# A change to a kernel

A Trainium2 kernel in raw Bass. Each change is traced through the code before it is run; then its result is given, and at the end why.

## The inputs

From the reference program:

~~~python
D_MODEL = 2048
BATCH = 1
SEQ = 256
DEPTH = 2
MIX_WIDTH = D_MODEL
SWA_WIDTH = MIX_WIDTH // 2
DN_WIDTH = MIX_WIDTH - SWA_WIDTH
HEAD_DIM = 64
N_Q_HEADS = SWA_WIDTH // HEAD_DIM
KV_GROUP = 8
N_KV_HEADS = N_Q_HEADS // KV_GROUP
WINDOW = 128
BLOCK = 128
ROPE_THETA = 10000.0
DN_HEAD_DIM = 128
DN_HEADS = DN_WIDTH // DN_HEAD_DIM
CONV_WIDTH = 4
CHUNK = 64
N_EXPERTS = 16
N_GROUPS = 4
EXPERTS_PER_GROUP = N_EXPERTS // N_GROUPS
TOP_K = 2
D_EXPERT = D_MODEL // 4
ALPHA = (2 * DEPTH) ** 0.25
BETA_INIT = (8 * DEPTH) ** -0.25
LN_EPS = 1e-5
RMS_EPS = 1e-6
SWA_KV_DIM = N_KV_HEADS * HEAD_DIM
DN_QKV_DIM = 3 * DN_WIDTH
PROJ_SIZES = (SWA_WIDTH, SWA_KV_DIM, SWA_KV_DIM, DN_QKV_DIM, DN_WIDTH, DN_HEADS, DN_HEADS)
PROJ_DIM = sum(PROJ_SIZES)
kernel_name = "hymba_swa_sink_gdn_grouped_moe_deepnorm"
_drawn_inputs = setup_inputs
def setup_inputs(seed: int = 0) -> dict:
    key = jax.random.key(seed)
    ks = jax.random.split(key, 20)
    f32 = jnp.float32
    def nrm(k, shape, scale):
        return jax.random.normal(k, shape, f32) * scale
    x = nrm(ks[0], (BATCH, SEQ, D_MODEL), 1.0)
    positions = jnp.broadcast_to(jnp.arange(SEQ, dtype=jnp.int32), (BATCH, SEQ))
    w_in = nrm(ks[1], (DEPTH, D_MODEL, PROJ_DIM), D_MODEL ** -0.5)
    attn_sinks = nrm(ks[2], (DEPTH, N_Q_HEADS), 0.5)
    conv_w = nrm(ks[3], (DEPTH, CONV_WIDTH, DN_QKV_DIM), CONV_WIDTH ** -0.5)
    a_log = jnp.log(jax.random.uniform(ks[4], (DEPTH, DN_HEADS), f32, 1.0, 16.0))
    dt = jnp.exp(jax.random.uniform(ks[5], (DEPTH, DN_HEADS), f32, math.log(1e-3), math.log(1e-1)))
    dt_bias = dt + jnp.log(-jnp.expm1(-dt))
    dn_norm_w = 1.0 + nrm(ks[6], (DEPTH, DN_HEAD_DIM), 0.02)
    w_out = nrm(ks[7], (DEPTH, MIX_WIDTH, D_MODEL), MIX_WIDTH ** -0.5 * BETA_INIT)
    ln1_g = 1.0 + nrm(ks[8], (DEPTH, D_MODEL), 0.02)
    ln1_b = nrm(ks[9], (DEPTH, D_MODEL), 0.02)
    router_w = nrm(ks[10], (D_MODEL, N_EXPERTS), D_MODEL ** -0.5)
    router_bias = nrm(ks[11], (N_EXPERTS,), 0.01)
    w_gate = nrm(ks[12], (DEPTH, N_EXPERTS, D_MODEL, D_EXPERT), D_MODEL ** -0.5)
    w_up = nrm(ks[13], (DEPTH, N_EXPERTS, D_MODEL, D_EXPERT), D_MODEL ** -0.5)
    w_down = nrm(ks[14], (DEPTH, N_EXPERTS, D_EXPERT, D_MODEL), D_EXPERT ** -0.5 * BETA_INIT)
    ln2_g = 1.0 + nrm(ks[15], (DEPTH, D_MODEL), 0.02)
    ln2_b = nrm(ks[16], (DEPTH, D_MODEL), 0.02)
    return {"x": x, "positions": positions, "w_in": w_in, "attn_sinks": attn_sinks,
            "conv_w": conv_w, "a_log": a_log, "dt_bias": dt_bias, "dn_norm_w": dn_norm_w,
            "w_out": w_out, "ln1_g": ln1_g, "ln1_b": ln1_b, "router_w": router_w,
            "router_bias": router_bias, "w_gate": w_gate, "w_up": w_up, "w_down": w_down,
            "ln2_g": ln2_g, "ln2_b": ln2_b}
def setup_inputs(seed=0):
    import zlib
    import numpy as np
    out = dict(_drawn_inputs(seed))
    spreads = {}
    factors = {'attn_sinks': 4.108, 'dn_norm_w': 3.969}
    for name, (base, spread) in spreads.items():
        noise = np.random.default_rng([zlib.crc32(name.encode()), seed]).standard_normal(out[name].shape)
        drawn = base * np.exp(spread * noise) if base else spread * noise
        out[name] = jnp.asarray(drawn.astype(out[name].dtype))
    for name, factor in factors.items():
        out[name] = (out[name] * factor).astype(out[name].dtype)
    return out
~~~

## The kernel

This version passes the check below. Parts that the changes do not touch are left out, as marked.

~~~python
from contextlib import ExitStack
import numpy as np
import concourse.bass as bass
from concourse import mybir
F32 = mybir.dt.float32
F32R = mybir.dt.float32r
I32 = mybir.dt.int32
ACT = mybir.ActivationFunctionType
ALU = mybir.AluOpType
AX = mybir.AxisListType
P = 128
WINDOW = 128
HEAD_DIM = 64
# ... lines 14 to 17 left out
SLOTS = 64
RING = 6
SIN_LIMIT = 3.1415925
class Signal:
    def __init__(self, sem, per):
        self.sem, self.per = sem, per
    def at(self, turn, n):
        return turn * self.per + n
class Steps:
    def __init__(self, eng, counted, turn):
        self.eng, self.counted, self.turn, self.n = eng, counted, turn, 0
    def do(self, ins):
        self.n += 1
        return ins.then_inc(self.counted.sem, 1)
    def sync(self):
        self.eng.wait_ge(self.counted.sem, self.counted.at(self.turn, self.n))
# ... lines 34 to 36 left out
    def close(self):
        if self.counted.per != self.n:
            raise ValueError(f"{self.counted.sem.name} takes {self.n} steps a turn, not {self.counted.per}")
# ... lines 40 to 44 left out
def trunk(nc, x_in, positions, w_in, attn_sinks, conv_w, a_log, dt_bias, dn_norm_w, w_out, ln1_g, ln1_b,
          router_w, router_bias, w_gate, w_up, w_down, ln2_g, ln2_b, out):
    depth, D, proj_dim = w_in.shape
    T = x_in.shape[1]
    NT = T // P
    KC = D // P
    n_q = attn_sinks.shape[1]
    q_dim = n_q * HEAD_DIM
# ... lines 53 to 56 left out
    n_kv = kv_dim // HEAD_DIM
    n_exp = router_w.shape[1]
# ... lines 59 to 61 left out
    EXTRA = 2 * T // SLOTS
    TURNS = n_exp + EXTRA
    assert n_exp % 2 == 0 and EXTRA % 2 == 0
    ALPHA = float((2 * depth) ** 0.25)
    HALF = n_dn // 2
    PANEL = 512
    PIECE = 4 * PANEL
    assert (T, NT, KC, HALF * P, FC) == (2 * P, 2, 16, PANEL, 4) and n_kv == 2 and dk == P
# ... lines 70 to 79 left out
    MIX_PIECES = 4 * (N_IN + N_OUT)
# ... lines 81 to 87 left out
    DOWN_ORDER = [1, 2, 3, 0]
    NORM_BANKS = [4, 6, 7, 5]
# ... lines 90 to 96 stand in the diff
    LEVELS = P.bit_length() - 1
    N_FLAGS = 3 * n_exp
    AB_AT, TAPS_AT, COLS_AT = T, T + 64, T + 64 + 12 * n_dn
    assert COLS_AT + 2 * depth * KC <= PANEL
    ctx = ExitStack()
    with ctx:
        def sb(name, shape, dt=F32):
            return ctx.enter_context(nc.sbuf_tensor(name, shape, dt))
        def signal(name, per):
            return Signal(ctx.enter_context(nc.semaphore(name)), per)
        ring = sb("ring", [P, RING, PIECE])
        x_nat = sb("x_nat", [P, NT, D])
        x_t = sb("x_t", [P, KC * T])
        xT = x_t[:, :].rearrange("p (c t) -> p c t", c=KC)
        mix_acc = sb("mix_acc", [P, KC * T])
        mixT = mix_acc[:, :].rearrange("p (c t) -> p c t", c=KC)
        acc = mix_acc[:, :].rearrange("p (t d) -> p t d", t=NT)
        region_a = sb("region_a", [P, 7168])
        region_a_at = nc.sbuf_base - 4 * 7168
        probs = region_a[:, 0:6144].rearrange("p (h k) -> p h k", h=n_q)
        def dn_mat(i):
            return region_a[:, i * 1024:(i + 1) * 1024].rearrange("p (t h c) -> p t h c", t=NT, h=HALF)
# ... lines 119 to 122 left out
        def dn_blocks(at):
            return region_a[:, at:at + 512].rearrange("p (t h c) -> p t h c", t=NT, h=HALF)
        inv_c, invt_c, masked = dn_blocks(3072), dn_blocks(3584), dn_blocks(5120)
        act_n = region_a[:, 0:PANEL]
        hid_n = region_a[:, PANEL:2 * PANEL]
        hid_t = region_a[:, 2 * PANEL:3 * PANEL].rearrange("p (f s) -> p f s", f=FC)
# ... lines 129 to 134 left out
        region_b = sb("region_b", [P, 6144])
        qkv_t = region_b[:, :].rearrange("p (f w h t) -> p f w h t", f=2, w=3, h=HALF)
        region_cd = sb("region_cd", [P, 2 * NT * q_dim])
        region_c = region_cd[:, 0:NT * q_dim]
        q_rot = region_c[:, :].rearrange("p (t n) -> p t n", t=NT)
        z_act = q_rot
        region_d = region_cd[:, NT * q_dim:]
        q_t = region_d[:, :].rearrange("p (c t) -> p c t", t=T)
        o_nat = region_d[:, :].rearrange("p (t n) -> p t n", t=NT)
        ln_par = region_cd[:, 0:2 * D].rearrange("p (g d) -> p g d", g=2)
        slot_gate = sb("slot_gate", [P, 1])
# ... lines 146 to 155 stand in the diff
        conv_y = conv_sq[:, 0:2 * PANEL].rearrange("p (a c) -> p a c", a=2)
        square = conv_sq[:, 2 * PANEL:].rearrange("p (a c) -> p a c", a=2)
        prob_t = sb("prob_t", [P, 4, 3 * P])
        prob_flat = prob_t[:, :, :].rearrange("p a c -> p (a c)")
        xg_half = [region_a[:, 6144:7168], prob_flat[:, 0:1024]]
        w_ab = prob_flat[:, 0:KC * 32].rearrange("p (k n) -> p k n", k=KC)
        ab_part = prob_flat[:, KC * 32:KC * 32 + T]
        logit_part = prob_flat[:, 0:2 * P].rearrange("p (t s) -> p t s", t=NT)
        pick2 = prob_flat[:, 1024:1024 + 2 * P].rearrange("p (t s) -> p t s", t=NT)
        v_beta = v_rot[:, :].rearrange("p (t h c) -> p t h c", t=NT, h=HALF)
# ... lines 166 to 181 left out
        level_full = region_a[:, 0:LEVELS * P].rearrange("p (v c) -> p v c", v=LEVELS)
        pair_full = region_a[:, LEVELS * P:(LEVELS + 1) * P]
        win_mask = sb("win_mask", [P, 3 * P])
        slot_id = sb("slot_id", [P, P])
        before = sb("before", [P, EPG, EPG])
        flag_exp = sb("flag_exp", [P, N_FLAGS])
        flag_off = sb("flag_off", [P, N_FLAGS])
        extra_id = sb("extra_id", [P, EXTRA])
        iota_i = sb("iota_i", [P, P], I32)
        inv_freq = sb("inv_freq", [P, HEAD_DIM // 2])
        cos_t = sb("cos_t", [P, NT, HEAD_DIM // 2])
        sin_t = sb("sin_t", [P, NT, HEAD_DIM // 2])
        ang = v_rot[:, 0:4 * NT * HEAD_DIM // 2].rearrange("p (a t f) -> p a t f", a=4, t=NT)
# ... lines 195 to 201 left out
        w_rout = sb("w_rout", [P, KC, 32])
# ... lines 203 to 224 left out
        ln2_cols = sb("ln2_cols", [P, 2, depth, KC])
        ln2_rows = region_b[0:2 * depth * KC, 0:P]
        ln_s = sb("ln_s", [P, 3, NT])
        r = sb("r", [P, 10, NT, n_exp])
        cmp_a = sb("cmp_a", [P, NT * N_GROUPS, EPG, EPG])
        cmp_b = sb("cmp_b", [P, NT * N_GROUPS, EPG, EPG])
# ... lines 231 to 237 stand in the diff
        ext = sb("ext", [P, 3, EXTRA])
        slot_of = sb("slot_of", [P, NT, TURNS + 2])
# ... lines 240 to 245 left out
        extra_e = sb("extra_e", [P, EXTRA], I32)
# ... lines 247 to 252 left out
        rope_act = signal("rope_act", 0)
        rope_dve = signal("rope_dve", 0)
# ... lines 255 to 261 stand in the diff
        taps_done = signal("taps_done", 1)
        ln1_loaded = signal("ln1_loaded", 32)
# ... lines 264 to 335 left out
        acc_ready = signal("acc_ready", 1)
# ... lines 337 to 343 left out
        route_ready = signal("route_ready", 1)
# ... lines 345 to 352 left out
        gateup_done = signal("gateup_done", 2)
# ... lines 354 to 360 left out
        down_done = signal("down_done", 4)
# ... lines 362 to 366 left out
        w_gate_v = w_gate.rearrange("l e (p j k) f -> (l e) p j (k f)", p=P, k=4)
        w_up_v = w_up.rearrange("l e (p j k) f -> (l e) p j (k f)", p=P, k=4)
# ... lines 369 to 385 stand in the diff
            s = Steps(pool, pool_steps, 0)
# ... lines 387 to 392 left out
            for i in range(HEAD_DIM // 2):
                f = np.float32(1.0) / np.power(np.float32(ROPE_THETA), np.float32(2 * i / HEAD_DIM))
# ... lines 395 to 453 left out
            s.link(pool.iota(iota_i[:, 0:N_FLAGS], pattern=[[0, 3], [1, n_exp]], base=0, channel_multiplier=0))
            s.link(pool.tensor_copy(flag_exp[:, :], iota_i[:, 0:N_FLAGS]))
            s.link(pool.iota(iota_i[:, 0:EXTRA], pattern=[[1, EXTRA]], base=1, channel_multiplier=0))
            s.link(pool.tensor_copy(extra_id[:, :], iota_i[:, 0:EXTRA]))
# ... lines 458 to 460 left out
        def _(sp):
            with nc.allow_non_contiguous_dma(reason="256 positions, one for each token's partition"):
                sp.dma_start(pos_i[:, :], positions.rearrange("b (t p) -> p (b t)", p=P)).then_inc(pos_loaded.sem, 16)
            for t in range(NT):
                sp.dma_start(x_nat[:, t, :], x_in[0, t * P:(t + 1) * P, :]).then_inc(x_loaded[t].sem, 16)
            for w, a in enumerate((ln2_g, ln2_b)):
                sp.dma_start(ln2_rows[w * depth * KC:(w + 1) * depth * KC, :], a.rearrange("l (k p) -> (l k) p", p=P))\
                    .then_inc(cols_loaded.sem, 16)
            sp.wait_ge(consts.sem, 1)
# ... lines 470 to 477 stand in the diff
                if src.shape[-1] != PANEL:
                    dst = dst[:, :, 0:src.shape[-1]]
                sp.dma_start(dst, src).then_inc(landed[n % RING].sem, 16)
            def expert_piece(n, experts, home):
                le = experts[n % 2]
                if n < 16:
                    w = (w_gate_v, w_up_v)[n // 8]
                    src = w[bass.ds(le, 1), :, n % 8 // 2, :].rearrange("a p f -> (a p) f")
                else:
                    src = w_down_v[bass.ds(le, 1), :, (n - 16) // 2, :].rearrange("a p d -> (a p) d")
# ... lines 488 to 516 stand in the diff
                first = sp.snap(l * (MIX_PIECES - 1) + pairs0 * PAIR_COUNTED) if l else 0
                def row(a):
                    return a[bass.ds(l, 1)].rearrange("a n -> (a n)").partition_broadcast(P)
                for n, (i, j) in enumerate(ORDER):
                    if i < N_IN:
                        kind, c0 = IN_PANELS[i]
                        width = 2 * kv_dim if kind == "kv" else PANEL
                        load(n, first, w_in_v[bass.ds(l, 1), :, 4 * j:4 * j + 4, c0:c0 + width]
                             .rearrange("a p k n -> (a p) k n"))
                    else:
                        c0 = (i - N_IN) * PANEL
                        load(n, first, w_out_v[bass.ds(l, 1), :, 4 * j:4 * j + 4, c0:c0 + PANEL]
# ... lines 529 to 542 left out
                    if i == N_IN + 3:
                        early = (l * n_exp, l * n_exp + 1)
                        if j == 0:
                            sp.wait_ge(to_done.sem, to_done.at(l, 4))
                            sp.dma_start(ln1_par[:, 0, :], row(ln1_g)).then_inc(ln1_loaded.sem, 16)
# ... lines 548 to 558 stand in the diff
                more = sp.value_load(extra_n[0:1, bass.ds(l, 1)], min_val=0, max_val=EXTRA // 2)
                with sp.If(more > 0):
                    with sp.Fori(0, more) as j:
                        e0 = sp.value_load(extra_e[0:1, bass.ds(j * 2, 1)], min_val=0, max_val=n_exp - 1)
# ... lines 563 to 569 stand in the diff
                for side in range(2):
                    cols = slice(side * D // 2, (side + 1) * D // 2)
                    sp.wait_ge(final_ready.sem, 2 * t + side + 1)
                    sp.dma_start(out[0, t * P:(t + 1) * P, cols], x_nat[:, t, cols]).then_inc(stored.sem, 16)
            sp.wait_ge(stored.sem, 16 * 2 * NT)
        @block.tensor
        def _(pe):
            pe.wait_ge(consts.sem, 1)
            def transposes(g, src, dst):
                for j in range(4):
                    last = pe.transpose(dst[:, j * P:(j + 1) * P], src(j), ident[:, :])
                return last
# ... lines 582 to 584 left out
            def turn_x(g, rnd, dst):
                t, c = g // 4, 4 * (g % 4)
                transposes(g, lambda j: x_nat[:, t, (c + j) * P:(c + j + 1) * P], dst).then_inc(xt_done.sem, 1)
            for l in range(depth):
                pairs0 = pairs1 if l else 0
                uses = pe.snap(l * MIX_USES + pairs0 * 2) if l else 0
                def arrived(n, before_):
                    pe.wait_ge(landed[n % RING].sem, (before_ + (n // RING + 1)) * 16)
# ... lines 593 to 598 left out
                def k_step(i, k, tiles=(0, 1)):
# ... lines 600 to 613 left out
                    if kk == 0 and tiles[0] == 0:
                        arrived(n, uses)
# ... lines 616 to 618 left out
                    def settle(m):
                        if kk == 0 and owed[0]:
                            m.then_inc(ring_free.sem, owed[0])
                            owed[0] = 0
                    if kind == "dn":
                        for c in range(4):
                            m = pe.matmul(b[c // 2][:, (c % 2) * T:(c % 2 + 1) * T],
                                          w[:, kk, c * P:(c + 1) * P], xT[:, k, :],
                                          start=(k == 0 and c % 2 == 0), stop=(k == KC - 1),
# ... lines 628 to 630 left out
                            if k == KC - 1 and c == 1:
                                m.then_inc(proj_done.sem, 1)
                    else:
                        lhs = mixT if kind == "out" else xT
                        for t in tiles:
                            m = pe.matmul(b[t][:, 0:width], lhs[:, k, t * P:(t + 1) * P],
                                          w[:, kk, 0:width], start=(k == 0), stop=(k == KC - 1))
                            if t == tiles[0]:
                                settle(m)
                            if k == KC - 1 and t == 0:
# ... lines 641 to 643 left out
                    if k == KC - 1:
                        m.then_inc(proj_done.sem, 1)
                        owed[0] += 1
                    elif kk == 3:
                        m.then_inc(ring_free.sem, 1)
                def last_panel():
                    i = N_IN + N_OUT - 1
                    pe.wait_ge(proj_read.sem, proj_read.at(l, i - 3))
                    for t in range(NT):
                        for k in range(KC):
# ... lines 654 to 659 left out
                            if t == k == 0:
                                m.then_inc(ring_free.sem, owed[0])
                            if t == 1 and kk == 3 and j < 3:
                                m.then_inc(ring_free.sem, 1)
# ... lines 664 to 938 left out
                def router(t, g):
                    for k in range(4 * g, 4 * g + 4):
                        a = k % 4
                        m = pe.matmul(bank[4][32 * a:32 * a + 32, t * P:(t + 1) * P], w_rout[:, k, :],
                                      xT[:, k, t * P:(t + 1) * P], start=(k < 4), stop=(k >= KC - 4))
# ... lines 944 to 984 left out
                def gather():
                    for b in range(4):
                        for j in range(4):
                            for t in range(NT):
                                c = 4 * b + j
                                m = pe.matmul(bank[GATHER_BANKS[b]][:, j * P:(j + 1) * P],
                                              x_nat[:, t, c * P:(c + 1) * P], pick2[:, t, :],
# ... lines 992 to 1003 left out
                pe.wait_ge(pick2_ready.sem, pairs0 + (l + 1))
# ... lines 1005 to 1007 left out
                def residual(t, c):
                    pe.matmul(bank[4 * t + c][:, :], ident[:, :], acc[:, t, c * PANEL:(c + 1) * PANEL],
                              start=True, stop=False)
                def scatter_on(t):
                    for c in range(4):
                        pe.matmul(bank[4 * t + c][:, :], scat[:, t, :], y_hi[:, c * PANEL:(c + 1) * PANEL],
                                  start=False, stop=False)
# ... lines 1015 to 1034 stand in the diff
                            here(n)
                            here(n + 1)
                            if w == 0:
                                pe.wait_ge(gather_read.sem, gather_read.at(q, j + 1))
                            for kk in range(4):
                                k = 4 * j + kk
                                for e in range(2):
                                    rows = slice(e * SLOTS, (e + 1) * SLOTS)
                                    m = pe.matmul(bank[2 + w][rows, :],
                                                  xg_half[k // 8][:, k % 8 * P + rows.start:k % 8 * P + rows.stop],
                                                  weights(n + e)[:, kk * PANEL:(kk + 1) * PANEL],
                                                  start=(k == 0), stop=(k == KC - 1))
                                    if k == 0 and w == 1 and e == 0:
                                        m.then_inc(ring_free.sem, 2)
                            m.then_inc(*((ring_free.sem, 2) if j < 3 else (gateup_done.sem, 1)))
                    pe.wait_ge(scat_ready.sem, q + (l + 1))
                    for t in range(NT):
                        m = pe.transpose(bank[0][:, t * P:(t + 1) * P], pick2[:, t, :], ident[:, :])
                        if t == 0:
                            m.then_inc(ring_free.sem, 2)
# ... lines 1055 to 1057 left out
                    if first:
                        m.then_inc(scat_put.sem, 8)
                    pe.wait_ge(y_ready.sem, (q + (l + 1)) * 4)
                    if not first:
                        scatter(q, range(5))
                    pe.wait_ge(hid_ready.sem, q + 1)
                    if not first:
# ... lines 1065 to 1068 left out
                    if not first:
                        scatter(q, [6, 7])
                    pe.wait_ge(hidt_read.sem, q + 1)
                    for f in range(FC):
                        n = 16 + 2 * f
                        if last and l == depth - 1 and f == 2:
# ... lines 1075 to 1080 left out
                        for c in DOWN_ORDER:
# ... lines 1082 to 1088 left out
                            if f == FC - 1:
                                m.then_inc(down_done.sem, 1)
                        if f < FC - 1:
                            m.then_inc(ring_free.sem, 2)
                    pe.wait_ge(scat_ready.sem, q + (l + 2))
                    pe.wait_ge(scat_added.sem, scat_added.at(q + l, 8))
                    if not last:
                        pe.wait_ge(pick2_ready.sem, q + (l + 2))
                        gather()
                last_pair = pe.value_load(last_pairs[0:1, bass.ds(l, 1)], min_val=n_exp // 2 - 1,
                                          max_val=depth * TURNS // 2)
                pair_turn(pairs0, first=True)
                with pe.Fori(pairs0 + 1, last_pair) as q:
                    pair_turn(pe.snap(q * 1))
                pair_turn(last_pair, last=True)
# ... lines 1104 to 1110 left out
                else:
                    for n, c in enumerate(DOWN_ORDER):
# ... lines 1113 to 1120 left out
        def _(act):
            act.wait_ge(consts.sem, 1)
            def take_x(layer, t):
                for g in (4 * t, 4 * t + 1):
# ... lines 1125 to 1129 left out
                    else:
                        for j in range(4):
                            c = g % 4 * 4 + j
                            m = act.activation(xT[:, c, t * P:(t + 1) * P], src[:, j * P:(j + 1) * P], ACT.Identity,
                                               scale=ln2_cols[:, 0, layer - 1, c:c + 1],
# ... lines 1135 to 1141 left out
            for l in range(depth):
                s = Steps(act, act_steps, l)
                def read_x(g, rnd, src):
                    t, c = g // 4, 4 * (g % 4)
                    act.wait_ge(xt_done.sem, xt_done.at(l, 8 * rnd + g + 1))
                    act.activation(xT[:, c:c + 4, t * P:(t + 1) * P],
                                   src[:, :].rearrange("p (c t) -> p c t", c=4), ACT.Copy).then_inc(xt_act.sem, 1)
# ... lines 1149 to 1154 left out
                act.activation(ab_part, bank[4][:, 0:T], ACT.Copy).then_inc(ab_part_read.sem, 1)
                act.wait_ge(ab_dve.sem, ab_dve.at(l, 1))
                act.activation(gates[:, 1], gates[:, 0], ACT.Exp, scale=-1.0).then_inc(ab_act.sem, 1)
                s.do(act.activation(gates[:, 7, 0], a_log_b[:, :], ACT.Exp))
                act.activation(gates[:, 8], gates[:, 9], ACT.Exp, scale=-1.0).then_inc(ab_act.sem, 1)
# ... lines 1160 to 1197 left out
                for h in range(n_q):
# ... lines 1199 to 1201 left out
                    act.activation(prob_t[:, h % 4, :], bank[4 + h % 2][:, 0:3 * P], ACT.Copy)\
# ... lines 1203 to 1211 left out
                act.activation(gate_rows_t[:, :], bank[7][:, 0:P], ACT.Copy).then_inc(rows_read.sem, 1)
# ... lines 1213 to 1221 left out
                def rms_root(half, t):
                    act.wait_ge(rms_arg.sem, rms_arg.at(l, 2 * half + t + 1))
                    act.activation(rms[:, 1], rms[:, 0], ACT.Sqrt, bias=eps_dn[:, 1:2], scale=1.0 / dk)\
                        .then_inc(rms_sqrt.sem, 1)
                silu_z(0)
                for half in range(2):
# ... lines 1228 to 1235 left out
                    s.do(act.activation(prob_t[:, 0:2, 0:2 * P], bank[7][:, :].rearrange("p (a c) -> p a c", a=2), ACT.Copy))
                    act.activation(v_new[:, 0].rearrange("p h c -> p (h c)"), bank[4][:, :], ACT.Copy)\
                        .then_inc(v0_ready.sem, 1)
                    act.wait_ge(s_done.sem, s_done.at(l, half + 1))
                    s.do(act.activation(o_nat[:, 0, half * PANEL:(half + 1) * PANEL], bank[5][:, :], ACT.Copy))
                    act.activation(prob_t[:, 2:4, 0:2 * P], bank[6][:, :].rearrange("p (a c) -> p a c", a=2), ACT.Copy)\
# ... lines 1242 to 1244 left out
                    act.activation(v_new[:, 1].rearrange("p h c -> p (h c)"), bank[4][:, :], ACT.Copy)\
                        .then_inc(v1_ready.sem, 1)
                    rms_root(half, 1)
                    for t in range(NT):
                        act.wait_ge(to_done.sem, to_done.at(l, 2 * half + t + 1))
                        c = q_dim // P + half * HALF
                        act.activation(mixT[:, c:c + HALF, t * P:(t + 1) * P],
                                       bank[4 + t][:, :].rearrange("p (c t) -> p c t", c=4), ACT.Copy)\
# ... lines 1253 to 1257 left out
                for g in range(7):
                    read_x(g, 1, bank[XT_BANKS[1][g]])
                    if g in (3, 6):
# ... lines 1261 to 1263 left out
                        act.activation(logit_part[:, g // 4, :], bank[4][:, g // 4 * P:(g // 4 + 1) * P], ACT.Copy)\
                            .then_inc(part_read.sem, 1)
                act.wait_ge(logit_done.sem, logit_done.at(l, 1))
                act.activation(r[:, 0].rearrange("p t e -> p (t e)"), bank[5][:, 64:64 + NT * n_exp],
                               ACT.Exp, scale=-1.0)\
# ... lines 1269 to 1278 stand in the diff
                        act.wait_ge(gather_done.sem, gather_done.at(n, b + 1))
                        act.activation(xg_half[b // 2][:, b % 2 * PANEL:(b % 2 + 1) * PANEL],
                                       bank[GATHER_BANKS[b]][:, :], ACT.Copy).then_inc(gather_read.sem, 1)
# ... lines 1282 to 1288 stand in the diff
                    act.activation(hid_t[:, :, :].rearrange("p f s -> p (f s)"), bank[2][:, :], ACT.Copy)\
                        .then_inc(hidt_read.sem, 1)
                    act.wait_ge(scat_put.sem, scat_put.at(q + l, 8))
                    for e in range(2):
# ... lines 1293 to 1298 stand in the diff
                        act.activation(y_hi[:, c * PANEL:(c + 1) * PANEL], bank[4 + c][:, :], ACT.Copy,
                                       scale=slot_gate[:, 0:1]).then_inc(hi_ready.sem, 1)
                    if not last:
# ... lines 1302 to 1308 stand in the diff
                    act.wait_ge(var_ready.sem, var_ready.at(l, 2 + t + 1))
                    act.activation(ln_s[:, 0, t:t + 1], mean_var[:, t, 1:2], ACT.Sqrt, bias=eps_dn[:, 2:3])\
                        .then_inc(ln_sqrt.sem, 1)
                    act.wait_ge(shift_ready.sem, shift_ready.at(l, t + 1))
                    if l == depth - 1:
                        for c in range(4):
                            m = act.activation(x_nat[:, t, c * PANEL:(c + 1) * PANEL], bank[4 * t + c][:, :], ACT.Identity,
                                               scale=ln_s[:, 1, t:t + 1], bias=ln_s[:, 2, t:t + 1])
# ... lines 1317 to 1319 left out
                    for side in range(2):
                        cols = slice(side * D // 2, (side + 1) * D // 2)
                        act.activation(x_nat[:, t, cols], acc[:, t, cols], ACT.Identity, scale=ln_s[:, 1, t:t + 1],
# ... lines 1323 to 1327 left out
        def _(dve):
            tt, ts, stt = dve.tensor_tensor, dve.tensor_scalar, dve.scalar_tensor_tensor
            dve.sem_inc(ring_free.sem, 2 * RING)
# ... lines 1331 to 1346 left out
            for l in range(depth):
# ... lines 1348 to 1373 left out
                else:
                    affine = Steps(dve, affine_steps, l - 1)
                    dve.wait_ge(affine_loaded.sem, affine_loaded.at(l - 1, 32))
                    for t in range(NT):
                        affine.do(tt(x_nat[:, t, :], x_nat[:, t, :], ln_par[:, 0, :], ALU.mult))
                    affine.sync()
                    for t in range(NT):
                        affine.do(tt(x_nat[:, t, :], x_nat[:, t, :], ln_par[:, 1, :], ALU.add))
# ... lines 1382 to 1425 left out
                if l == 0:
                    dve.tensor_copy(ln2_cols[:, :, :, :].rearrange("p w l k -> p (w l k)"),
                                    bank[4][:, COLS_AT:COLS_AT + 2 * depth * KC]).then_inc(cols_read.sem, 1)
# ... lines 1429 to 1506 left out
                for j in range(n_q // 2):
                    dve.wait_ge(pv_done.sem, pv_done.at(l, 2 * j + 2))
                    dve.tensor_copy(mixT[:, j, :], bank[6 + j % 2][:, 0:T]).then_inc(pv_read.sem, 1)
# ... lines 1510 to 1719 left out
                while step < N_FLAGS:
                    s.do(dve.tensor_copy(cum[:, 1 - side, 0:step], cum[:, side, 0:step]))
                    s.link(tt(cum[:, 1 - side, step:], cum[:, side, step:], cum[:, side, 0:N_FLAGS - step], ALU.add))
                    side, step = 1 - side, 2 * step
                s.link(ts(ext[:, 2, 0:EXTRA // 2], extra_id[:, ::2], cum[:, side, N_FLAGS - 1:N_FLAGS], None,
                          ALU.is_le))
                s.link(dve.tensor_reduce(ext[:, 2, EXTRA - 1:EXTRA], ext[:, 2, 0:EXTRA // 2], AX.X, ALU.add))
                s.do(dve.tensor_copy(extra_n[:, bass.ds(l, 1)], ext[:, 2, EXTRA - 1:EXTRA]))
                n_pairs_f = ext[:, 2, EXTRA - 1:EXTRA]
# ... lines 1729 to 1734 left out
                s.link(tt(hot[:, :, :], bc(cum[:, side, :], 1, EXTRA), bc(extra_id[:, :], 2, N_FLAGS), ALU.is_equal))
                s.link(tt(hot[:, :, :], hot[:, :, :], bc(flags[:, :], 1, EXTRA), ALU.mult))
                s.link(tt(hot_w[:, :, :], hot[:, :, :], bc(flag_exp[:, :], 1, EXTRA), ALU.mult))
                s.link(dve.tensor_reduce(ext[:, 0, :], hot_w[:, :, :], AX.X, ALU.add))
                s.link(tt(hot_w[:, :, :], hot[:, :, :], bc(flag_off[:, :], 1, EXTRA), ALU.mult))
# ... lines 1740 to 1743 left out
                for t in range(NT):
                    h1 = hot_w[:, :, 0:n_exp]
                    s.link(tt(h1, hot_e[:, :, :], bc(slot1[:, t, :], 1, EXTRA), ALU.mult))
                    s.link(dve.tensor_reduce(slot_of[:, t, n_exp:TURNS], h1, AX.X, ALU.add))
                    s.link(tt(h1, hot_e[:, :, :], bc(gate[:, t, :], 1, EXTRA), ALU.mult))
# ... lines 1749 to 1755 stand in the diff
                n_pairs = dve.value_load(pair_n[0:1, 0:1], min_val=n_exp // 2, max_val=TURNS // 2)
                def add_scattered(i, pieces=range(8)):
                    for n in pieces:
                        t, c = n // 4, n % 4
                        dve.wait_ge(scat_put.sem, scat_put.at(i + l, n + 1))
                        a = acc[:, t, c * PANEL:(c + 1) * PANEL]
                        tt(a, bank[SCATTER_BANKS[n]][:, :], a, ALU.add).then_inc(scat_added.sem, 1)
                def pair_turn(pair, q, first=False):
                    dve.wait_ge(gateup_done.sem, q * 2 + 2)
                    dve.wait_ge(silu_ready.sem, q + 1)
                    tt(hid_n, bank[3][:, :], act_n, ALU.mult).then_inc(hid_ready.sem, 1)
                    if first:
                        dve.wait_ge(scat_put.sem, scat_put.at(q + l, 8))
                        dve.sem_inc(scat_added.sem, 8)
                    else:
                        add_scattered(q)
                    pick_pair(pair * 2 + 2).then_inc(pick2_ready.sem, 1)
                    for n, c in enumerate(DOWN_ORDER):
                        dve.wait_ge(hi_ready.sem, q * 4 + (n + 1))
                        cols = slice(c * PANEL, (c + 1) * PANEL)
# ... lines 1776 to 1781 stand in the diff
                def shift(t):
                    dve.wait_ge(ln_sqrt.sem, ln_sqrt.at(l, 2 + t + 1))
# ... lines 1784 to 1786 left out
                for t in range(NT):
# ... lines 1788 to 1799 left out
                    for c in range(4):
                        statistics(t, c, acc)
# ... lines 1802 to 1810 left out
            for t in range(NT):
                halves = [slice(side * D // 2, (side + 1) * D // 2) for side in range(2)]
                for side, cols in enumerate(halves):
                    dve.wait_ge(layer_open.sem, layer_open.at(depth, 2 * t + side + 1))
                    tt(x_nat[:, t, cols], x_nat[:, t, cols], ln_par[:, 0, cols], ALU.mult).then_inc(final_steps.sem, 1)
                for side, cols in enumerate(halves):
                    dve.wait_ge(final_steps.sem, 2 * t + side + 1)
                    tt(x_nat[:, t, cols], x_nat[:, t, cols], ln_par[:, 1, cols], ALU.add).then_inc(final_ready.sem, 1)
# ... lines 1819 to 1836 left out
~~~

## The check

Each version is built for the chip and then run in the instruction-level simulator with its race detector on. The run must end, and the outputs must be finite and agree with the reference within bounds. A version can fail by a data race, a semaphore race, a deadlock, NaN or inf, wrong values, a read of memory that it has not written, or a refusal by the build. The simulator fills memory that was never written with NaN and refuses most reads of bytes that still belong to an earlier tile.

## Change 1, to the kernel above

~~~diff
--- before.py
+++ after.py
@@ -90,7 +90,8 @@
     XT_BANKS = [[0, 2, 5, 6, 1, 3, 4, 7], [2, 3, 6, 7, 0, 1, 2, 3]]
     EXP_SLOTS = 2 * RING
     PAIR_PIECES = 24
-    FIRST = 4
+    FIRST = 5
+    ONCE = 14
     PAIR_COUNTED = PAIR_PIECES - 2
     assert MIX_PIECES % RING == 0 and PAIR_PIECES == 2 * EXP_SLOTS
     MIX_USES = MIX_PIECES // RING
@@ -146,10 +147,12 @@
         ln_tmp = region_a[:, 0:D]
         ln1_par = region_a[:, D:3 * D].rearrange("p (g d) -> p g d", g=2)
         gate_col = sb("gate_col", [P, NT, 2])
-        k_rot = sb("k_rot", [P, NT, n_kv, 2, HEAD_DIM])
-        v_nat = sb("v_nat", [P, NT, n_kv * HEAD_DIM])
-        k_t = sb("k_t", [P, n_kv, T])
-        v_rot = sb("v_rot", [P, 2 * PANEL])
+        KR, VN, KT = NT * n_kv * 2 * HEAD_DIM, NT * n_kv * HEAD_DIM, n_kv * T
+        region_k = sb("region_k", [P, KR + VN + KT + 2 * PANEL])
+        k_rot = region_k[:, 0:KR].rearrange("p (t h r d) -> p t h r d", t=NT, h=n_kv, r=2)
+        v_nat = region_k[:, KR:KR + VN].rearrange("p (t n) -> p t n", t=NT)
+        k_t = region_k[:, KR + VN:KR + VN + KT].rearrange("p (h t) -> p h t", h=n_kv)
+        v_rot = region_k[:, KR + VN + KT:]
         rot_a = v_rot[:, 0:PANEL]
         rot_b = v_rot[:, PANEL:2 * PANEL]
         conv_sq = sb("conv_sq", [P, 4 * PANEL])
@@ -231,7 +234,7 @@
         gr = sb("gr", [P, 3, NT, N_GROUPS])
         cum = sb("cum", [P, 2, N_FLAGS])
         flags = sb("flags", [P, N_FLAGS])
-        route_tmp = v_rot[:, 0:2 * EXTRA * N_FLAGS + EXTRA * n_exp]
+        route_tmp = region_a[:, 0:2 * EXTRA * N_FLAGS + EXTRA * n_exp]
         hot = route_tmp[:, 0:EXTRA * N_FLAGS].rearrange("p (j i) -> p j i", j=EXTRA)
         hot_w = route_tmp[:, EXTRA * N_FLAGS:2 * EXTRA * N_FLAGS].rearrange("p (j i) -> p j i", j=EXTRA)
         hot_e = route_tmp[:, 2 * EXTRA * N_FLAGS:].rearrange("p (j e) -> p j e", j=EXTRA)
@@ -255,7 +258,7 @@
         rope_steps = signal("rope_steps", 0)
         affine_steps = signal("affine_steps", 2 * NT)
         ring_free = signal("ring_free", 0)
-        landed = [signal(f"landed{i}", 0) for i in range(2 * RING)]
+        landed = [signal(f"landed{i}", 0) for i in range(2 * RING + 2)]
         first_landed = [signal(f"first_landed{i}", 1) for i in range(FIRST)]
         layer_open = signal("layer_open", 4)
         small_loaded = signal("small_loaded", 96)
@@ -369,17 +372,23 @@
         w_down_v = w_down.rearrange("l e (f p) d -> (l e) p f d", p=P)
         def piece(n):
             return ring[:, n % RING, :].rearrange("p (k n) -> p k n", k=4)
-        exp_slot = [ring[:, 4, :], ring[:, 5, :], x_t[:, 0:PIECE], x_t[:, PIECE:2 * PIECE]]
-        exp_slot += [region_b[:, n * PIECE:(n + 1) * PIECE] for n in range(3)] + [conv_sq[:, :]]
-        exp_slot += [ring[:, n, :] for n in range(4)]
-        exp_landed = landed[4:] + landed[:4]
-        first_slot = [region_cd[:, n * PIECE:(n + 1) * PIECE] for n in range(2)]
-        first_slot += [region_a[:, 1792 + n * PIECE:1792 + (n + 1) * PIECE] for n in range(2)]
+        exp_slot = [region_b[:, n * PIECE:(n + 1) * PIECE] for n in range(3)] + [conv_sq[:, :]]
+        exp_slot += [ring[:, n, :] for n in (3, 4, 5, 0, 1, 2)]
+        exp_slot += [region_cd[:, n * PIECE:(n + 1) * PIECE] for n in range(2)]
+        exp_slot += [x_t[:, n * PIECE:(n + 1) * PIECE] for n in range(2)]
+        exp_landed = landed[8:12] + landed[3:6] + landed[0:3] + landed[12:14] + landed[6:8]
+        first_slot = [mix_acc[:, n * PIECE:(n + 1) * PIECE] for n in range(2)]
+        first_slot += [region_a[:, 1792 + n * PIECE:1792 + (n + 1) * PIECE] for n in range(2)] + [region_k[:, 0:PIECE]]
+        def slot_of_piece(n):
+            if n < 7:
+                return n + 7
+            return (n - 7) % 10
+        def home_of(n):
+            return exp_slot[slot_of_piece(n)], exp_landed[slot_of_piece(n)]
         def first_home(n):
-            if EXP_SLOTS <= n < EXP_SLOTS + FIRST:
-                return first_slot[n - EXP_SLOTS], first_landed[n - EXP_SLOTS]
-            slot = (n + FIRST) % EXP_SLOTS if n < EXP_SLOTS else n % EXP_SLOTS
-            return exp_slot[slot], exp_landed[slot]
+            if ONCE <= n < ONCE + FIRST:
+                return first_slot[n - ONCE], first_landed[n - ONCE]
+            return home_of(n)
         block = ctx.enter_context(nc.Block())
         @block.gpsimd
         def _(pool):
@@ -470,8 +479,10 @@
             def load(n, counted, src):
                 if n >= RING:
                     sp.wait_ge(ring_free.sem, counted + (n + 1 + RING))
-                elif l and n < 2:
-                    sp.wait_ge(ring_free.sem, counted + (n + 11))
+                elif l and n < 3:
+                    sp.wait_ge(ring_free.sem, counted + (n + 5))
+                elif l and n == 3:
+                    sp.wait_ge(ring_free.sem, counted + 12)
                 elif l:
                     sp.wait_ge(down_done.sem, pairs0 * 4)
                 dst = piece(n)
@@ -488,29 +499,38 @@
                 dst, arrived = home
                 sp.dma_start(dst, src).then_inc(arrived.sem, 16)
             def first_pair(counted, experts, l):
-                for n in range(4, 9):
-                    sp.wait_ge(ring_free.sem, counted + (n + 4))
+                for i, n in enumerate((0, 1, 2, 11, 12)):
+                    sp.wait_ge(ring_free.sem, counted + (i + 8))
                     expert_piece(n, experts, first_home(n))
                 sp.wait_ge(proj_done.sem, proj_done.at(l, 2 * (N_IN + N_OUT)))
-                expert_piece(9, experts, first_home(9))
+                for n in (13, 14, 15):
+                    expert_piece(n, experts, first_home(n))
                 sp.wait_ge(ln_done.sem, ln_done.at(l, 8))
-                for n in (14, 15):
+                for n in (16, 17):
                     expert_piece(n, experts, first_home(n))
                 sp.wait_ge(logit_done.sem, logit_done.at(l, 1))
-                for n in (10, 11):
+                for n in (5, 6):
                     expert_piece(n, experts, first_home(n))
-                for n in range(16, PAIR_PIECES):
-                    sp.wait_ge(ring_free.sem, counted + (n - 3))
+                for n in range(ONCE + FIRST, PAIR_PIECES):
+                    sp.wait_ge(ring_free.sem, counted + (n + 3))
                     expert_piece(n, experts, first_home(n))
-            def expert_pair(counted, turn, experts):
+            def expert_pair(counted, turn, experts, second=False):
                 for n in range(PAIR_PIECES):
-                    if n >= EXP_SLOTS:
+                    if second and n in (0, 1, 2, 7, 8):
+                        sp.wait_ge(ring_free.sem, counted + (n - 9))
+                    elif n < 3:
+                        sp.wait_ge(ring_free.sem, counted + (n + 5))
+                    elif n < 7:
+                        sp.wait_ge(ring_free.sem, counted + (n - 9))
+                    elif n < 12:
                         sp.wait_ge(ring_free.sem, counted + (n + 1))
-                    elif n < EXP_SLOTS - 2:
-                        sp.wait_ge(ring_free.sem, counted + (n + 1 + PAIR_PIECES - PAIR_COUNTED))
+                    elif n < 14:
+                        sp.wait_ge(down_done.sem, turn * 4)
+                    elif n < 17:
+                        sp.wait_ge(ring_free.sem, counted + (n - 1))
                     else:
-                        sp.wait_ge(down_done.sem, turn * 4)
-                    expert_piece(n, experts, (exp_slot[n % EXP_SLOTS], exp_landed[n % EXP_SLOTS]))
+                        sp.wait_ge(ring_free.sem, counted + (n + 3))
+                    expert_piece(n, experts, home_of(n))
             for l in range(depth):
                 pairs0 = sp.value_load(pairs[0:1, bass.ds(l, 1)], min_val=l * n_exp // 2,
                                        max_val=depth * TURNS // 2) if l else 0
@@ -548,11 +568,12 @@
                             sp.dma_start(ln1_par[:, 1, :], row(ln1_b)).then_inc(ln1_loaded.sem, 16)
                         elif j == 1:
                             sp.wait_ge(o_ready.sem, o_ready.at(l, 2))
-                        for m in ((), (0, 1), (2, 3), (12, 13))[j]:
+                        for m in ((), (7, 8), (9, 10), (3, 4, 18))[j]:
                             expert_piece(m, early, first_home(m))
                 first_e = first + (MIX_PIECES - 1)
                 first_pair(first_e, (l * n_exp, l * n_exp + 1), l)
-                with sp.Fori(1, n_exp // 2) as e:
+                expert_pair(first_e + PAIR_COUNTED, pairs0 + 1, (l * n_exp + 2, l * n_exp + 3), second=True)
+                with sp.Fori(2, n_exp // 2) as e:
                     expert_pair(first_e + e * PAIR_COUNTED, pairs0 + e, (l * n_exp + e * 2, l * n_exp + e * 2 + 1))
                 sp.wait_ge(route_ready.sem, l + 1)
                 sp.sem_inc(route_seen.sem, 1)
@@ -563,7 +584,7 @@
                         e1 = sp.value_load(extra_e[0:1, bass.ds(j * 2 + 1, 1)], min_val=0, max_val=n_exp - 1)
                         expert_pair(first_e + (n_exp // 2 + j) * PAIR_COUNTED, pairs0 + (n_exp // 2 + j),
                                     (l * n_exp + e0, l * n_exp + e1))
-                sp.wait_ge(ring_free.sem, first_e + (2 * RING + 14))
+                sp.wait_ge(ring_free.sem, first_e + (n_exp // 2 - 1) * PAIR_COUNTED + more * PAIR_COUNTED + (2 * RING + 5))
                 sp.dma_start(ln_par[:, 0, :], row(ln2_g)).then_inc(affine_loaded.sem, 16)
                 sp.dma_start(ln_par[:, 1, :], row(ln2_b)).then_inc(affine_loaded.sem, 16)
             for t in range(NT):
@@ -1015,20 +1036,21 @@
                         pe.matmul(bank[4 * t + c][:, :], scat[:, t, :], y_lo[:, c * PANEL:(c + 1) * PANEL],
                                   start=False, stop=True).then_inc(scat_put.sem, 1)
                 def pair_turn(q, first=False, last=False):
-                    uses_e, uses_o = (l + 1) * MIX_USES + q * 2, q * 2
+                    uses_e, uses_o, uses_s = (l + 1) * MIX_USES + q * 2, q * 2, q
                     if l or not first:
                         uses_e, uses_o = pe.snap(uses_e), pe.snap(uses_o)
                     def weights(n):
-                        return first_home(n)[0] if first else exp_slot[n % EXP_SLOTS]
+                        return first_home(n)[0] if first else home_of(n)[0]
                     def here(n):
-                        slot, again = n % EXP_SLOTS, n // EXP_SLOTS
-                        if first and n < EXP_SLOTS:
-                            slot = (n + FIRST) % EXP_SLOTS
-                        if first and EXP_SLOTS <= n < EXP_SLOTS + FIRST:
-                            pe.wait_ge(first_landed[n - EXP_SLOTS].sem, first_landed[n - EXP_SLOTS].at(l, 1) * 16)
+                        slot = slot_of_piece(n)
+                        if first and ONCE <= n < ONCE + FIRST:
+                            pe.wait_ge(first_landed[n - ONCE].sem, first_landed[n - ONCE].at(l, 1) * 16)
                             pe.sem_inc(exp_landed[slot].sem, 16)
+                        elif slot >= 10:
+                            pe.wait_ge(exp_landed[slot].sem, (uses_s + 1) * 16)
                         else:
-                            pe.wait_ge(exp_landed[slot].sem, ((uses_o if 2 <= slot < 8 else uses_e) + (again + 1)) * 16)
+                            uses = uses_e if slot >= 4 else uses_o
+                            pe.wait_ge(exp_landed[slot].sem, (uses + (2 if n >= ONCE else 1)) * 16)
                     for w in range(2):
                         for j in range(4):
                             n = 8 * w + 2 * j
@@ -1269,10 +1291,6 @@
                     .then_inc(logit_exp.sem, 1)
                 act.sem_inc(scat_ready.sem, 1)
                 act.sem_inc(y_ready.sem, 4)
-                for t in range(NT):
-                    m = act.activation(acc[:, t, :].rearrange("p (q c) -> p q c", c=KC),
-                                       x_nat[:, t, :].rearrange("p (c q) -> p q c", c=KC), ACT.Copy, scale=ALPHA)
-                m.then_inc(acc_ready.sem, 1)
                 pairs0 = pairs1 if l else 0
                 def gather_out(n):
                     for b in range(4):
@@ -1282,7 +1300,7 @@
                 gather_out(pairs0)
                 act.wait_ge(moe_open.sem, l + 1)
                 pairs1 = act.value_load(pairs[0:1, bass.ds(l + 1, 1)], min_val=n_exp // 2, max_val=depth * TURNS // 2)
-                def pair_turn(q, last):
+                def pair_turn(q, last, first=False):
                     act.wait_ge(gateup_done.sem, q * 2 + 1)
                     act.activation(act_n, bank[2][:, :], ACT.Silu).then_inc(silu_ready.sem, 1)
                     act.wait_ge(hidt_done.sem, q + 1)
@@ -1293,6 +1311,12 @@
                         rows = slice(e * SLOTS, (e + 1) * SLOTS)
                         act.activation(slot_gate[rows, :], bank[0][rows, NT * P + e:NT * P + e + 1], ACT.Copy)
                     act.activation(scat_rows[:, :], bank[0][:, 0:NT * P], ACT.Copy).then_inc(scat_ready.sem, 1)
+                    if first:
+                        act.wait_ge(gateup_done.sem, q * 2 + 2)
+                        for t in range(NT):
+                            m = act.activation(acc[:, t, :].rearrange("p (q c) -> p q c", c=KC),
+                                               x_nat[:, t, :].rearrange("p (c q) -> p q c", c=KC), ACT.Copy, scale=ALPHA)
+                        m.then_inc(acc_ready.sem, 1)
                     act.wait_ge(scat_ready.sem, q + (l + 2))
                     for n, c in enumerate(DOWN_ORDER):
                         act.wait_ge(down_done.sem, q * 4 + (n + 1))
@@ -1302,7 +1326,9 @@
                         gather_out(q + 1)
                 last_pair = act.value_load(last_pairs[0:1, bass.ds(l, 1)], min_val=n_exp // 2 - 1,
                                            max_val=depth * TURNS // 2)
-                with act.Fori(pairs0, last_pair) as q:
+                act.wait_ge(route_ready.sem, l + 1)
+                pair_turn(pairs0, False, first=True)
+                with act.Fori(pairs0 + 1, last_pair) as q:
                     pair_turn(act.snap(q * 1), False)
                 pair_turn(last_pair, True)
                 for t in range(NT):
@@ -1749,7 +1775,6 @@
                     s.link(dve.tensor_reduce(gate_of[:, t, n_exp:TURNS], h1, AX.X, ALU.add))
                     s.link(tt(slot_of[:, t, n_exp:TURNS], slot_of[:, t, n_exp:TURNS], ext[:, 1, :], ALU.subtract))
                     s.link(ts(slot_of[:, t, n_exp:TURNS], slot_of[:, t, n_exp:TURNS], -1.0, None, ALU.add))
-                dve.wait_ge(acc_ready.sem, acc_ready.at(l, 1))
                 dve.sem_inc(route_ready.sem, 1)
                 pairs0 = pairs1 if l else 0
                 pairs1 = dve.value_load(pairs[0:1, bass.ds(l + 1, 1)], min_val=n_exp // 2, max_val=depth * TURNS // 2)
@@ -1776,6 +1801,7 @@
                         stt(out=y_lo[:, cols], in0=bank[4 + c][:, :], scalar=slot_gate[:, 0:1], in1=y_hi[:, cols],
                             op0=ALU.mult, op1=ALU.subtract).then_inc(y_ready.sem, 1)
                 pair_turn(0, pairs0, first=True)
+                dve.wait_ge(acc_ready.sem, acc_ready.at(l, 1))
                 with dve.Fori(1, n_pairs) as pair:
                     pair_turn(pair, dve.snap(pairs0 + pair))
                 dve.wait_ge(cols_read.sem, 1)
~~~

### Trace

1. The hunks in order.
- `FIRST` 4→5, new `ONCE = 14`.
- `k_rot`, `v_nat`, `k_t`, `v_rot` become views of one `region_k`.
- `route_tmp` moves from `v_rot` to `region_a`.
- `landed` gains two semaphores, and `first_landed` one.
- `exp_slot` grows to 14 entries with new `exp_landed`, `first_slot`, `slot_of_piece`, `home_of`.
- `load`: `ring_free` thresholds for n<4.
- `first_pair` gets a new order, and it and `expert_pair` get new waits; a `second` case is added.
- Early pieces become (7,8), (9,10), (3,4,18).
- The `ln_par` load gets a later wait.
- PE `weights`/`here` use the new counts.
- ACT: the `acc` copy moves into the first `pair_turn`, with a `route_ready` wait before it.
- DVE: the `acc_ready` wait moves behind its first pair.

2. Space and views. `KR`=2·2·2·64=512, `VN`=256, `KT`=512, plus 1024 = 2304 floats, the sum of the four old tensors, so SBUF does not grow. `region_k[:, 0:PIECE]` covers 0:2048, ending inside `v_rot` (1280:2304). Three semaphores are added; the total is not printed in full, but the signal lines span about 120 lines against the 256 semaphores on the core, of which some are reserved.

3. `ring_free` arithmetic. DVE seeds 12. One pair adds 2 per j for pieces 0..5, 2 at `k == 0 and w == 1` (6,7), 6 for 8..13, 2 at the transpose (14,15), 6 for 16..21: 22 = `PAIR_COUNTED`. Pieces 22,23 are covered by `down_done`. Piece n of the current pair is free at counted+n+13, of the previous pair at counted+n-9.

4. Slots. Pieces 0..6 take slots 7..13, 7..16 take 0..9, 17..23 take 0..6. Predecessors in `expert_pair`:
- n=0..2: previous 14..16, counted+n+5, as coded.
- n=3..6: the same piece before, n-9, as coded.
- n=7..11: previous 17..21, n+1, as coded.
- n=12,13: previous 22,23, `turn * 4`, as coded.
- n=14..16: own 0..2, n-1, as coded.
- n=17..23: own 7..13, n+3, as coded.

In the second pair slots 7,8,9,0,1 last held the first pair's 0,1,2,7,8, because 14..18 lived in `first_slot`; n-9 is right there. Pieces 9..11 follow 19..21, which did go home.

5. First pair. Ring pieces M-6+i of the mix are free at first+M+7+i = first_e+8+i, so ring 0..4 take `counted + (i + 8)`, and pieces 0,1,2,11,12 map to ring 0,1,2,3,4. Piece 13 (ring 5) waits for `proj_done`. Pieces 19..23 wait n+3: 19 follows 9, 12+10=22. Correct. All 24 are issued: 7,8,9,10,3,4,18 early; 0,1,2,11,12; 13..17; 5,6; 19..23.

6. Can SP's order deadlock? Piece 23 needs 26, met once pieces 0..13 are consumed, all of them issued earlier. Piece 12 of a later pair needs the previous `down_done`, whose pieces are already issued. No cycle.

7. PE's counts. Slots 4..9 are ring: `(l+1)*MIX_USES + 2q`. Slots 0..3: 2q. Slots 10..13: q. Pieces 14..23 are second uses. In the first pair PE adds 16 to `exp_landed` for slots 7,8,9,0,1 itself. Question: the second pair's piece 0 may now land on `landed[0]` before that `sem_inc`; can a wait be met by the wrong increment? For slot 7 the first-pair wait (base+1) precedes the freeing of piece 0. Piece 14 waits on `first_landed[0]`, not on `landed[0]`. The next wait is base+3, which needs both the PE increment and the DMA, and no fourth increment can exist before it. Slots 0 and 1 go the same way. Unambiguous.

8. Next layer's `load`: ring 0..2 last held 14..16 (n+5), ring 3 held 21 (12), ring 4,5 held 22,23 (`down_done`). Each matches, and ring slots still count two per pair.

9. `mix_acc` holds pieces 14,15 after the final `proj_done`, when the output projection has read `mixT`. `acc` is now written after `gateup_done` q·2+2, attached to the last up matmul, which reads 15. The Trainium skill's TensorE page states that matmuls complete in program order, so 14 is read as well. DVE adds into `acc` only from its second pair, behind `acc_ready`; its first pair only does `dve.sem_inc(scat_added.sem, 8)`. DVE's first pair waits on `hi_ready`, which ACT gives after the copy; before the copy ACT waits on nothing that DVE gives behind `acc_ready`. No cycle.

10. `region_a` 1792:5888 now holds 16,17, read later than before, in the down projection. The owners of 1536:6144 are in left-out lines. The visible late writers are `y_hi`, `y_lo` and `scat_rows`. `y_hi` follows `down_done`, raised at f=3 after f=0 was read. `scat_rows` is written before that; its address is not printed. It needs 256 columns, and 1536:1792 is exactly free between `hid_t` and the piece, while 2·2048 fits `y_hi` and `y_lo` over the pieces. That is suggestive but not proof: a residual risk.

11. `route_tmp` is 2·8·48+128 = 896 floats in `region_a` 0:896, over `act_n` and `hid_n`. Could ACT's Silu write `act_n` while DVE still uses `hot`? ACT now has `act.wait_ge(route_ready.sem, l + 1)` before its first pair. The increment is a bare `dve.sem_inc`, and a sequencer increment alone does not show completion. The preceding op is `s.link`, and the `cum` loop shows `link` must wait after its op: the next trip reads what it wrote. So the routing ops are complete. `hid_n` is DVE's own, later. The 896 floats miss 1792 and `xg_half` at 6144. `ln_tmp` is finished before the logits exist.

12. `region_k` gets piece 18 at j==3, after SP's `to_done` 4, which comes after both delta-net halves. `k_t`, `v_nat` and `v_beta` feed work that precedes those transposes, on PE in order. Its visible later user, `route_tmp`, has been moved away. Piece 18 is read at f=1, long before the next layer writes `k_rot`. Aliases in left-out lines cannot be checked.

13. `region_cd` is now slots 10,11 in every pair, so `ln_par` must wait for the last pair's pieces 3,4: counted_last+12+5, with counted_last = first_e+(8+more-1)·22. The line says exactly that, and `more` is loaded outside the `If`. Pieces 3,4 enter `region_cd` where 12,13 did. `x_t` pieces 5,6 wait for `logit_done`, after the router has read `xT`.

14. ACT's loop: pairs `pairs0`, then `pairs0 + 1` to `last_pair`, then the last, the same shape as PE's. At least eight pairs exist. `slot_gate` and bank 0 keep their order.

15. All counts agree and no cycle shows. The riskiest access is Silu's write into the routing scratch, closed by the `route_ready` wait behind `s.link`; next come left-out aliases of `region_a` and `region_k`. The forecast is a pass.

Verdict before the run: it passes the check (chance of passing: 80 in 100).

### Result

The version passed the check.

## Why change 1 passed

A near version failed with a data race:

~~~text
RaceCondition: Single-core race (core 0)
WRITE(conv_sq) without proper synchronization with prior op WRITE(conv_sq) that updates landed11 to 16, but this WRITE only waited on landed11 >= 0. Both are SDMA packets (numbered per (queue, engine) ring, over the whole run, in the order their producers registered them): prior is packets on HWDGE queue of SP (qSPDynamicHW) engines 0,1,2,3,4,5,6,7,8,9,10,11,12,13,14,15 (#77 on engine 0); current is packets on HWDGE queue of SP (qSPDynamicHW) engines 0,1,2,3,4,5,6,7,8,9,10,11,12,13,14,15 (#82 on engine 0): same ring (engine 0), but no packet from #77 up to (not including) #82 carries DMB or WB [cut]
[cut]
~~~

From that version to this one:

~~~diff
--- before.py
+++ after.py
@@ -381,5 +381,5 @@
         first_slot += [region_a[:, 1792 + n * PIECE:1792 + (n + 1) * PIECE] for n in range(2)] + [region_k[:, 0:PIECE]]
         def slot_of_piece(n):
-            if 3 <= n < 7:
+            if n < 7:
                 return n + 7
             return (n - 7) % 10
~~~

The easiest place to break is the mapping of 24 pieces onto 14 slots, because every `ring_free` threshold assumes one particular predecessor in each slot. `if n < 7: return n + 7` sends 0..6 to slots 7..13; `(n - 7) % 10` sends 7..16 to 0..9 and 17..23 to 0..6. A reused slot therefore always has the predecessor whose release its wait counts: piece 0 goes to ring 0, which `counted + (i + 8)` frees.

With `3 <= n < 7`, piece 0 falls through to (0-7)%10 = 3, and pieces 1 and 2 to slots 4 and 5. Slot 3 is `conv_sq[:, :]`, signalled by `landed[11]`, and piece 10 has the same slot. SP issues 10 early through `(9, 10)`, then 0 first in `first_pair`, whose wait concerns the mix's ring. Nothing waits for piece 10 to land or be read, hence two writes of `conv_sq` and `landed11 >= 0`. The message names the buffer but not the pieces; the printed code gives them. `landed11 to 16` is that semaphore's first increment, which comes from piece 10 of the first layer, and the next piece that SP sends to slot 3 is 0.

The rule comes from the message and from the Trainium skill's DMA page: two DMAs on one ring are not ordered in their writes; a wait on the completion semaphore orders them.

The trace in hindsight. No step on which the forecast rests proved false. One sentence of step 10 says too much: not all owners of `region_a` 1536:6144 are left out, since `ln1_par = region_a[:, D:3 * D]` is printed and lies at 2048:6144. Step 4 decided it: its recount of predecessors (n+5, n-9, n+1, n-1, n+3) holds for the printed mapping, and step 5 places pieces 0,1,2,11,12 on ring 0 to 4, as their waits need. Steps 10 and 12 rested on left-out owners of `region_a` and `region_k`, and step 11 inferred what `link` does from the `cum` loop. The pass settles those doubts for the simulator's run, where no race or wrong value appeared; it settles nothing about the chip.

To carry over. When a change remaps DMA pieces to buffer slots, list the slot of every piece from the mapping function, wrap-around of negative remainders included, and check that each load's wait counts the release of the piece that last held that slot.
